# A change to a kernel

A Trainium2 kernel in Tile. Each change is traced through the code before it is run; then its result is given, and at the end why.

## The inputs

From the reference program:

~~~python
D_MODEL = 1024
BATCH = 1
SEQ = 128
DEPTH = 1
DEC_BATCH = 1
DEC_SEQ = 512
PAST_LEN = 128
F32 = jnp.float32
GRID_W = 64
DA_HEADS = 4
DA_HEAD_DIM = 64
DA_WIDTH = DA_HEADS * 2 * DA_HEAD_DIM
ROPE_PAIRS_PER_AXIS = DA_HEAD_DIM // 4
ROPE_BASE = 10000.0
Q_BLOCK = 128
RW_HEADS = 8
RW_HEAD_DIM = 64
RW_WIDTH = RW_HEADS * RW_HEAD_DIM
DECAY_LORA = 64
AAA_LORA = 64
GATE_LORA = 128
RW_COLS = 3 * RW_WIDTH + DECAY_LORA + AAA_LORA + GATE_LORA
RW_LNX_EPS = 64e-5
N_IN = 3 * DA_WIDTH + RW_COLS + 2 * D_MODEL
D_FF = 2816
CONV_W = 3
LN_EPS = 1e-5
ALPHA = (2.0 * DEPTH) ** 0.25
BETA = (8.0 * DEPTH) ** -0.25
kernel_name = 'hybrid_diffattn_birwkv7_prefix_dit_step'
_drawn_inputs = setup_inputs
def setup_inputs(seed: int = 0) -> dict:
    key = jax.random.key(seed)
    ks = iter(jax.random.split(key, 48))
    def nrm(shape, scale):
        return scale * jax.random.normal(next(ks), shape, F32)
    L = DEPTH
    D = D_MODEL
    return {
        'x_prompt': nrm((BATCH, SEQ, D), 1.0),
        'x_sample': nrm((DEC_BATCH, DEC_SEQ, D), 1.0),
        'cache_k': nrm((DEC_BATCH, L, PAST_LEN, DA_HEADS, 2, DA_HEAD_DIM), 1.0),
        'cache_v': nrm((DEC_BATCH, L, PAST_LEN, DA_HEADS, 2 * DA_HEAD_DIM), 1.0),
        'state_rwkv': nrm((DEC_BATCH, L, 2, RW_HEADS, RW_HEAD_DIM, RW_HEAD_DIM), 0.1),
        'c': nrm((DEC_BATCH, D), 1.0),
        'c_ctx': nrm((D,), 1.0),
        'w_ada': nrm((L, D, 6 * D), D ** -0.5),
        'b_ada': nrm((L, 6 * D), 0.02),
        'w_in': nrm((L, D, N_IN), D ** -0.5),
        'rw_mu': jax.random.uniform(next(ks), (L, 2, RW_COLS), F32, 0.0, 0.5),
        'rw_w0': nrm((L, 2, RW_WIDTH), 0.5),
        'rw_w_up': nrm((L, 2, DECAY_LORA, RW_WIDTH), 0.5 * DECAY_LORA ** -0.5),
        'rw_a0': nrm((L, 2, RW_WIDTH), 0.3),
        'rw_a_up': nrm((L, 2, AAA_LORA, RW_WIDTH), AAA_LORA ** -0.5),
        'rw_g_up': nrm((L, GATE_LORA, RW_WIDTH), GATE_LORA ** -0.5),
        'rw_k_k': 0.85 + nrm((L, RW_WIDTH), 0.05),
        'rw_k_a': 1.0 + nrm((L, RW_WIDTH), 0.05),
        'rw_r_k': nrm((L, RW_HEADS, RW_HEAD_DIM), 0.1),
        'rw_lnx_g': 1.0 + nrm((L, RW_WIDTH), 0.05),
        'rw_lnx_b': nrm((L, RW_WIDTH), 0.02),
        'da_lambda': nrm((L, 4, DA_HEAD_DIM), 0.1),
        'da_subln_g': 1.0 + nrm((L, 2 * DA_HEAD_DIM), 0.05),
        'w_o_attn': nrm((L, DA_WIDTH, D), DA_WIDTH ** -0.5),
        'w_o_rwkv': nrm((L, RW_WIDTH, D), RW_WIDTH ** -0.5),
        'w_out': nrm((L, D, D), BETA * D ** -0.5),
        'ln1_g': 1.0 + nrm((L, D), 0.05),
        'ln1_b': nrm((L, D), 0.02),
        'w_up': nrm((L, D, 2 * D_FF), D ** -0.5),
        'conv_w': nrm((L, CONV_W, D_FF), CONV_W ** -0.5),
        'conv_b': nrm((L, D_FF), 0.02),
        'w_down': nrm((L, D_FF, D), BETA * D_FF ** -0.5),
        'ln2_g': 1.0 + nrm((L, D), 0.05),
        'ln2_b': nrm((L, D), 0.02),
    }
def setup_inputs(seed=0):
    import zlib
    import numpy as np
    out = dict(_drawn_inputs(seed))
    spreads = {}
    factors = {'state_rwkv': 8.0,
     'rw_lnx_g': 8.0,
     'rw_lnx_b': 48.707,
     'da_lambda': 2.856,
     'da_subln_g': 8.0,
     'ln1_b': 2.996,
     'conv_b': 8.0,
     'ln2_b': 2.844}
    for name, (base, spread) in spreads.items():
        noise = np.random.default_rng([zlib.crc32(name.encode()), seed]).standard_normal(out[name].shape)
        drawn = base * np.exp(spread * noise) if base else spread * noise
        out[name] = __import__('jax').numpy.asarray(drawn.astype(out[name].dtype))
    for name, factor in factors.items():
        out[name] = (out[name] * factor).astype(out[name].dtype)
    return out
~~~

## The kernel

This version passes the check below. Parts that the changes do not touch are left out, as marked.

~~~python
import math
from contextlib import ExitStack
import numpy as np
import concourse.bass as bass
import concourse.tile as tile
from concourse import mybir
from concourse.masks import make_identity
from concourse._compat import with_exitstack
F32 = mybir.dt.float32
F32R = mybir.dt.float32r
AF = mybir.ActivationFunctionType
ALU = mybir.AluOpType
AX = mybir.AxisListType
PSUM = bass.MemoryType.PSUM
P = 128
TP, TS, T = 128, 512, 640
D = 1024
KB = D // P
DFF = 2816
NJ = DFF // P
ALPHA = 2.0 ** 0.25
LN_EPS = 1e-5
LNX_EPS = 64e-5
LAM_INIT = 0.8 - 0.6 * math.exp(-0.3 * 0)
HALF = T // 2
NCH = 10
CH = 64
FH = 1
QSB = 3
PINL = 0
LATE = (0, 0, 0, 0)
HJ, HR = 99, 6
TA = 0
FILLS = (1, 5, 0, 3, 5)
GROUPS = (5, 5, 5, 7)
XQ, XB, SB, GB = (), 2, 4, 7
ULO = ()
EX = (2, 5)
USM = (0, 1, 2, 3)
GLP = 0
FP = 0
UPB = 1
RXA = 1
TJS = 5
BD = ((1,1),(2,1),(3,1),(4,0),(4,1))
KV = ()
KS = ()
MQ = 0
PRE = 'gvggg'
RNB = ((0, 5),)
ADB = 8
AD = (0, 4, 8, 12, 16, 18, 18, 18, 18)
EVA = (1,2,3)
EVZ = (1, 3)
TP_ = (2,)
TPZ = (2,)
LOP = (0,3)
LOZ = (2,3)
EH = math.exp(-0.5)
@with_exitstack
def tile_layer(ctx, tc, x_prompt, x_sample, cache_k, cache_v, state_rwkv, c, c_ctx, w_ada, b_ada, w_in,
# ... lines 62 to 66 left out
    def chain(prev, bi):
        if prev is not None:
            tc.add_manual_dep(bi.ins, prev.ins.name,
                              mybir.DependencyInfo(mybir.DependencyClass.NoSync, mybir.DependencyReason.DATA),
                              reason="psum group order")
        return bi
    const = ctx.enter_context(tc.tile_pool(name="const", bufs=1))
    wpool = ctx.enter_context(tc.tile_pool(name="wpool", bufs=2))
    psD = ctx.enter_context(tc.tile_pool(name="psD", bufs=2, space=PSUM))
    ident = const.tile([P, P], F32, name="ident")
    make_identity(nc, ident)
    mhalf = const.tile([P, 1], F32, name="mhalf")
# ... lines 79 to 85 left out
    def flat(ap):
        while len(ap.shape) > 1:
            names = " ".join(f"d{i}" for i in range(len(ap.shape)))
            ap = ap.rearrange(f"{names} -> ({names})")
        return ap
    vT = const.tile([P, 288], F32, name="vT")
    def load_vecs(lst, base, pool, queue, **kw):
        tl = pool.tile([P, P], F32, name=f"vrow{base}", **kw)
        r = 0
        for name, ap, n in lst:
            queue.dma_start(out=tl[r:r + n, :], in_=flat(ap).rearrange("(a p) -> a p", p=P))
            vcol[name] = base + r
            r += n
        return tl, r, base
    def turn_vecs(tl, r, base, pool, **kw):
        ps = pool.tile([P, 512], F32, name="ps_v", **kw)
        nc.tensor.transpose(out=ps[:, 0:r], in_=tl[0:r, :], identity=ident[0:r, 0:r])
        nc.vector.tensor_copy(out=vT[:, base:base + r], in_=ps[:, 0:r])
    def vec(name, k=0, n=1):
        return vT[:, vcol[name] + k:vcol[name] + k + n]
    s32 = const.tile([P, KB, 32], F32, name="s32")
    sil = const.tile([P, 2 * KB], F32, name="sil")
    modT = const.tile([P, 48, 2], F32, name="modT")
    mod_dram = tc.dram_tile([2, 6 * D], F32, name="mod_dram")
    def ada_steps(c0, n, load, ps, small):
# ... lines 111 to 113 left out
        def step(kb):
            wa = load(w_ada[kb * P:(kb + 1) * P, c0:c0 + n])
            if bank[0] is None:
                bank[0] = psD.tile([P, 512], F32, name="ps_d")
            elif callable(bank[0]):
                bank[0] = bank[0]()
            ps = bank[0]
            for j in range(4):
                prev[0] = chain(prev[0], nc.tensor.matmul(ps[32 * j:32 * j + 32, 0:wd], s32[:, kb, :], wa[:, j * wd:(j + 1) * wd],
                                start=kb == 0, stop=kb == KB - 1))
        def finish():
            bias, adas, ps = small("ada_b"), small("adas"), bank[0]
            nc.gpsimd.memset(bias, 0.0)
            for v in range(2):
                nc.scalar.dma_start(out=bias[v::32, 0:wd], in_=b_ada[c0:c0 + n].rearrange("(j n) -> j n", n=wd))
            nc.vector.tensor_tensor(out=adas[:, 0:wd], in0=ps[:, 0:wd], in1=bias[:, 0:wd], op=ALU.add)
            for v in range(2):
                (nc.gpsimd if MQ == 1 and n == 512 else nc.sync if MQ == 2 and n == 512 else nc.scalar).dma_start(out=mod_dram[v, c0:c0 + n].rearrange("(j n) -> j n", n=wd), in_=adas[v::32, 0:wd])
            ps2 = psD.tile([P, 512], F32, name="ps_d")
            nj = wd // P
            for jj in range(nj):
                nc.tensor.transpose(out=ps2[:, jj * P:(jj + 1) * P], in_=adas[:, jj * P:(jj + 1) * P], identity=ident)
            nc.vector.tensor_copy(
                out=modT[:, c0 // P:(c0 + n) // P, :].rearrange("p (j jj) v -> p j jj v", j=4),
                in_=ps2[:, 0:wd].rearrange("p (jj j r) -> p j jj r", jj=nj, j=4)[:, :, :, 0:2])
        return [lambda kb=kb: step(kb) for kb in range(KB)] + [finish]
    def ada_pool(pool, n, bufs):
        def load(src):
            wa = pool.tile([P, n], F32, name="wa", tag="wa", bufs=bufs)
            nc.sync.dma_start(out=wa, in_=src)
            return wa
        return load, lambda nm: pool.tile([P, 512], F32, name=nm, tag=nm, bufs=1)
    def mod(vec_i, kb, v):
        return modT[:, vec_i * 8 + kb, v:v + 1]
    SLAB = 4
    pin = tc.keep_in_program_order
    def load_w(src, kb, ncol=P, lo_eng=None, pin=lambda i: i):
        slabs = []
        for s0 in range(0, kb, SLAB):
            n = min(SLAB, kb - s0)
            ws = wpool.tile([P, n, ncol], F32, name="ws", tag="ws", bufs=3)
            pin(nc.sync.dma_start(out=ws, in_=src[s0 * P:(s0 + n) * P, :].rearrange("(k p) n -> p k n", p=P)))
            wh = wpool.tile([P, n, ncol], F32R, name="wh", tag="wh", bufs=3)
            wl = wpool.tile([P, n, ncol], F32R, name="wl", tag="wl", bufs=3)
            nc.scalar.copy(out=wh, in_=ws)
            (lo_eng or nc.gpsimd).tensor_tensor(out=wl, in0=ws, in1=wh.bitcast(F32), op=ALU.subtract)
            slabs.append((s0, n, wh, wl))
        return slabs
    def dense(slabs, kb, xh, xl, evac, extra=0, new=None):
        pss = [None, None]
        for s0, n, wh, wl in slabs:
            for hf in range(2):
                sl = slice(hf * (HALF + extra), extra + (hf + 1) * HALF)
                if s0 == 0:
                    pss[hf] = new() if new else psD.tile([P, 512], F32, name="ps_d")
# ... lines 169 to 176 left out
    def split(hi, lo, src, lo_eng=None):
        nc.scalar.copy(out=hi, in_=src)
        (lo_eng or nc.vector).tensor_tensor(out=lo, in0=src, in1=hi.bitcast(F32), op=ALU.subtract)
# ... lines 180 to 182 left out
    dv = const.tile([P, 14 + 8 + 8 + 4 + 4 + 4 + 1], F32, name="dv")
# ... lines 184 to 189 left out
    hpool = h_ctx.enter_context(tc.tile_pool(name="hpool", bufs=1, side="right"))
    hh = hpool.tile([P, KB, 2 + T], F32R, name="hh")
    hl = hpool.tile([P, KB, 2 + T], F32R, name="hl")
    def project_in(w, evac, scale=1.0, new=None):
        def ev(hf, pd):
            if hf == 0:
                ev.bs = const.tile([P, 2], F32, name="bs", tag="bs", bufs=2)
                nc.vector.tensor_scalar(out=ev.bs, in0=pd[:, 0:2], scalar1=scale, scalar2=None, op0=ALU.mult)
                evac(slice(0, TP), pd[:, 2:2 + TP], ev.bs[:, 0:1])
                evac(slice(TP, HALF), pd[:, 2 + TP:2 + HALF], ev.bs[:, 1:2])
            else:
                evac(slice(HALF, T), pd, ev.bs[:, 1:2])
        dense(w, KB, hh, hl, ev, 2, new)
    W_RW = 1536
    psR = mixin.enter_context(tc.tile_pool(name="psR", bufs=1, space=PSUM))
    def bank(pool, tag, bufs=1):
        return pool.tile([P, 512], F32, name="ps_" + tag, tag=tag, bufs=bufs)
    cb = mixin.enter_context(tc.tile_pool(name="cb", bufs=1))
    mk = cb.tile([P, 2, P], F32, name="mk")
    nc.sync.dma_start(out=mk, in_=masks.rearrange("d p n -> p d n"))
    bl = cb.tile([P, 2, P], F32, name="bl")
    nc.sync.dma_start(out=bl, in_=blocks.rearrange("d p n -> p d n"))
    bones, cmat = bl[:, 0, :], bl[:, 1, :]
    scm = cb.tile([P, NCH, 65], mybir.dt.bfloat16, name="scm")
    nc.gpsimd.memset(scm, 1.0)
    nc.gpsimd.memset(scm[:, :, 0:1], 0.0)
    raw = [cb.tile([P, 644], F32, name=f"raw{i}") for i in range(2)]
    for rt in raw:
        nc.gpsimd.memset(rt, 0.0)
    lw, xw, xa = (cb.tile([P, T], F32R, name=n_) for n_ in ("lw", "xw", "xa"))
    sg = cb.tile([P, T], F32, name="sg")
    with tc.tile_pool(name="start", bufs=1) as sp, tc.tile_pool(name="psS", bufs=2, space=PSUM) as psS:
        xts = [sp.tile([P, 5, 256], F32, name=f"xt{q}") for q in range(4)]
        wst = [sp.tile([P, SLAB, P], F32, name=f"wst{q}") for q in range(4)]
        shb = sp.tile([P, 512], F32, name="shb")
        sh = sp.tile([P, KB, 32], F32, name="sh")
        shh, shl = (sp.tile([P, KB, 32], F32R, name=n_) for n_ in ("shh", "shl"))
        v0 = load_vecs(vecs0, 256, sp, nc.scalar)
        wfh, wfl = (sp.tile([P, KB, 4, P], F32R, name=n_) for n_ in ("wfh", "wfl"))
        wab = [sp.tile([P, KB, 256], F32, name=f"wa{q}") for q in range(6)]
        def load_first(b, blk):
            for s0 in (0, SLAB):
                ws = wst[2 * (b % 2) + s0 // SLAB]
                nc.sync.dma_start(out=ws, in_=w_in[s0 * P:(s0 + SLAB) * P, W_RW + blk * P:W_RW + (blk + 1) * P].rearrange("(k p) n -> p k n", p=P))
                split(wfh[:, s0:s0 + SLAB, b, :], wfl[:, s0:s0 + SLAB, b, :], ws, nc.gpsimd)
        def load_ada1(y, q):
            wa = wab[q] if y else wab[(q + 4) % 6]
            nc.sync.dma_start(out=wa, in_=w_ada[:, D * y + 256 * q:D * y + 256 * q + 256].rearrange("(k p) n -> p k n", p=P))
            return wa
        def ada1(ps, was, turned, dst, bias):
# ... lines 240 to 247 left out
            adas = sp.tile([P, n * P], F32, name="adas", tag=f"adas{n}", bufs=2 if n == 1 else 1)
# ... lines 249 to 256 left out
        def first_dense(b, pss, kbs):
            for hf in range(2):
                sl = slice(2 + hf * HALF, 2 + (hf + 1) * HALF)
                for kb in kbs:
                    for z, (w, x) in enumerate(((wfh, hh), (wfh, hl), (wfl, hh))):
                        nc.tensor.matmul(pss[hf][:, 0:HALF], w[:, kb, b, :], x[:, kb, sl], start=kb == 0 and z == 0, stop=kb == KB - 1 and z == 2)
# ... lines 263 to 272 left out
        pss = [[psD.tile([P, 512], F32, name="ps_d") for _ in range(2)], [bank(psR, "m", 2) for _ in range(2)]]
        for q in range(4):
# ... lines 275 to 278 left out
            ps = psS.tile([P, 512], F32, name="ps_ada", tag="ada")
# ... lines 280 to 299 left out
        ps, ps2 = (psS.tile([P, 512], F32, name="ps_ada", tag="ada") for _ in range(2))
# ... lines 301 to 305 left out
        ps = psS.tile([P, 512], F32, name="ps_ada", tag="ada")
# ... lines 307 to 312 left out
        ps = psS.tile([P, 512], F32, name="ps_ada", tag="ada")
        for b in range(4):
            nc.tensor.transpose(out=ps[:, b * 32:(b + 1) * 32], in_=shb[0:32, b * P:(b + 1) * P], identity=ident[0:32, 0:32])
        bias0 = cb.tile([P, 4, 2], F32, name="bias0")
# ... lines 317 to 330 left out
        firsts = [[psD.tile([P, 512], F32, name="ps_d") for _ in range(2)], [bank(psR, "m", 2) for _ in range(2)]]
# ... lines 332 to 334 left out
    def token_shift(blk, out, pool, first=None, new=None):
        rt = raw[nraw[0] % 2]
        nraw[0] += 1
        def evac(cols, pd, bias):
            o = 1 if cols.start == 0 else 3
            nc.scalar.activation(out=rt[:, o + cols.start:o + cols.stop], in_=pd, func=AF.Identity, bias=bias)
# ... lines 341 to 346 left out
        tmp = pool.tile([P, 650], F32, name="shtmp", tag="f", bufs=FB)[:, 0:642]
# ... lines 348 to 352 left out
    psX = mixin.enter_context(tc.tile_pool(name="psX", bufs=2, space=PSUM))
    nx = [0]
    def newx():
        nx[0] += 1
        return None if len(fills) <= sum(LATE) or nx[0] % 2 == 0 else lambda: psX.tile([P, 512], F32, name="ps_x", tag="x")
    rwctx = ExitStack()
    FB = 8
    rp = rwctx.enter_context(tc.tile_pool(name="rp", bufs=1, reuse_waits="tile"))
    def ft(name, w=T):
        return rp.tile([P, 650], F32, name=name, tag="f", bufs=FB)[:, 0:w]
# ... lines 363 to 373 left out
    R = [dict() for _ in range(4)]
    def rw_a(i):
        cs = slice(i * P, (i + 1) * P)
        upw = cb.tile([P, 2, P], F32, name="upw", tag="upw", bufs=1)
        nc.sync.dma_start(out=upw[0:64], in_=rw_w_up[:, :, cs].rearrange("d k n -> k d n"))
        nc.sync.dma_start(out=upw[64:128], in_=rw_a_up[:, :, cs].rearrange("d k n -> k d n"))
        ups_ = rp.tile([P, 2, 2, P], F32R, name="ups", tag="ups", bufs=UPB)
# ... lines 381 to 384 left out
        gup = cb.tile([P, P], F32, name="gup", tag="gup", bufs=2)
        nc.sync.dma_start(out=gup, in_=rw_g_up[:, cs])
        st_in = cb.tile([64, 2, 2, 64], F32, name="st_in", tag="st_in", bufs=2)
        for d in range(2):
            nc.sync.dma_start(out=st_in[:, d], in_=state_rwkv[d, 2 * i:2 * i + 2].rearrange("h v k -> v h k"))
        r, kr = (rp.tile([P, T], F32, name=n_, tag="rk", bufs=2) for n_ in ("r", "kr"))
        v = rp.tile([P, T], F32, name="v", tag="v", bufs=2)
# ... lines 392 to 395 left out
    def rsqrt_heads(x, op, floor):
        ps = bank(psR, "m", 2)
        for b in range(5):
            nc.tensor.matmul(ps[:, 2 * b:2 * b + 2], x[:, b * P:(b + 1) * P], bones[:, 0:P:64], start=True, stop=True)
        rn = rp.tile([P, 5, 2], F32, name="rn", tag="rn", bufs=2)
        nc.vector.tensor_scalar(out=rn, in0=ps[:, 0:10].rearrange("p (b e) -> p b e", e=2), scalar1=floor, scalar2=None, op0=op)
        for b0, b1 in RNB:
            nc.gpsimd.tensor_tensor(out=rn[:, b0:b1], in0=rn[:, b0:b1], in1=mhalf.unsqueeze(2).broadcast_to([P, b1 - b0, 2]), op=ALU.pow)
        return rn
    def spread(rn):
        rx = ft("rx").rearrange("p (b m) -> p b m", m=P)
        for b0, b1 in RNB:
            (nc.scalar.copy if RXA == 1 else nc.gpsimd.tensor_copy if RXA == 2 else nc.vector.tensor_copy)(
                out=rx[:, b0:b1].rearrange("p b (e m) -> p b e m", e=2), in_=rn[:, b0:b1].unsqueeze(3).broadcast_to([P, b1 - b0, 2, CH]))
        for hf in range(2):
            ps = bank(psR, "m", 2)
            for t0, n, b, o in ((0, 128, 0, 0), (128, 128, 1, 0), (256, 64, 2, 0), (0, 64, 2, 64), (64, 128, 3, 0), (192, 128, 4, 0))[3 * hf:3 * hf + 3]:
                nc.tensor.matmul(ps[:, t0:t0 + n], rx[:, b, :], ident[:, o:o + n], start=True, stop=True)
            yield ps
    PE_ = [nc.vector if ch == "v" else nc.gpsimd for ch in PRE]
    def rw_b(i):
# ... lines 417 to 423 left out
        AR = [rp.tile([P, NCH, 2, CH], F32, name=f"AR{d}", tag=f"ar{d}", bufs=2) for d in range(2)]
        BK = [rp.tile([P, NCH, 2, CH], F32, name=f"BK{d}", tag="bk", bufs=2) for d in range(2)]
        gs = rp.tile([P, 2, 12], F32, name="gs", tag="gs", bufs=2)
# ... lines 427 to 429 left out
        for d in range(2):
            ld = rp.tile([P, NCH, 65], F32, name="ld", tag="f", bufs=FB)
# ... lines 432 to 445 left out
            E = ld
# ... lines 447 to 449 left out
            tm = rp.tile([P, NCH], F32, name="tm", tag="tm", bufs=2)
# ... lines 451 to 459 left out
            md = rp.tile([P, NCH], F32, name="md", tag="md", bufs=2)
# ... lines 461 to 463 left out
            big = rp.tile([P, NCH, 65], F32, name="big", tag="f", bufs=FB)
# ... lines 465 to 488 left out
    def rw_c(i):
        AR, BK, v, vrev = (R[i][k] for k in ("AR", "BK", "v", "vrev"))
        MS = rp.tile([P, 4 * NCH, P], F32, name="MS", tag="ms")
# ... lines 492 to 510 left out
    def rw_d(i):
        BK, v, vrev = (R[i][k] for k in ("BK", "v", "vrev"))
        UV = rp.tile([P, 2, 2, NCH, CH], F32, name="UV", tag="uv")
# ... lines 514 to 522 left out
        BT = rp.tile([P, 2 * NCH, P], F32, name="BT", tag="bt")
# ... lines 524 to 530 left out
    def rw_i(i):
        MS = R[i]["MS"]
        X = rp.tile([104, 32, 32], F32, name="X", tag="st")
        tmp = rp.tile([104, 256], F32, name="tmpx", tag="tmpx")
# ... lines 535 to 563 left out
    def rw_m(i):
        AR, BT, UV, gs, st_in, MS = (R[i][k] for k in ("AR", "BT", "UV", "gs", "st_in", "MS"))
        Y11 = rp.tile([32, 40, 32], F32, name="Y11", tag="bk", bufs=2)
        nc.vector.transpose(out=Y11, in_=MS[0:32, :, 0:32])
        Vt = rp.tile([64, 40, 32], F32, name="Vt", tag="bk", bufs=2)
# ... lines 569 to 582 left out
        ST = rp.tile([P, 2, NCH, CH], F32, name="ST", tag="st")
# ... lines 584 to 588 left out
        FS = rp.tile([P, 2, CH], F32, name="FS", tag="fs")
# ... lines 590 to 600 left out
        def step(ins, rs, state, last):
            ps = bank(psR, "ch", 2)
            r1, pu, pst = (ps[:, 128 * q:128 * q + 128] for q in range(3))
            if state:
# ... lines 605 to 608 left out
                R1 = rp.tile([64, 2, 2, CH], F32, name="R1", tag="r1", bufs=2)
# ... lines 610 to 626 left out
            for k, (d, cc) in enumerate(ins):
# ... lines 628 to 632 left out
                else:
                    S0g = rp.tile([P, CH], F32, name="S0g", tag="s0g", bufs=3)
# ... lines 635 to 641 left out
        fo = rp.tile([64, 2, P], F32, name="fo", tag="tmpx")
# ... lines 643 to 648 left out
    def rw_e(i):
        AR, MS, UV, ST = (R[i][k] for k in ("AR", "MS", "UV", "ST"))
# ... lines 651 to 691 left out
    OB = 4
    AQ = nc.scalar
    PQ = nc.sync
    fl = fctx.enter_context(tc.tile_pool(name="fill", bufs=1, side="right", reuse_waits="tile"))
    rope = fl.tile([P, 2, 72], F32, name="rope")
    nc.sync.dma_start(out=rope, in_=rope_t.rearrange("a p n -> p a n"))
    def turn(eng, x, a):
        x3 = x.rearrange("p (y x) -> p y x", x=64)
        eng.tensor_tensor(out=x3, in0=x3, in1=rope[:, a, 0:8].unsqueeze(2).broadcast_to([P, 8, 64]), op=ALU.mult)
        eng.tensor_tensor(out=x3, in0=x3, in1=rope[:, a, 8:72].unsqueeze(1).broadcast_to([P, 8, 64]), op=ALU.mult)
    def values(n4):
        vt = fl.tile([P, T], F32, name="vt", tag="o", bufs=OB)
        def evac(cols, pd, bias):
            nc.scalar.activation(out=vt[:, cols], in_=pd, func=AF.Identity, bias=bias)
        project_in(load_w(w_in[:, 1024 + n4 * P:1024 + (n4 + 1) * P], KB), evac, new=newx())
        vs = fl.tile([P, 5, P], F32, name="vs", tag="o", bufs=OB)
        for z0, nz in ((0, 4), (4, 1)):
            ps = psD.tile([P, 512], F32, name="ps_d")
# ... lines 710 to 714 left out
    def qk(h, col, out, scale, keyoff):
        w = load_w(w_in[:, col:col + P], KB)
        def evac(cols, pd, bias):
            nc.scalar.activation(out=out[:, cols], in_=pd, func=AF.Identity, scale=scale, bias=bias)
        project_in(w, evac, scale, newx())
        sw = fl.tile([P, TS], F32, name="sw", tag="o", bufs=OB)
        for b in range(4):
            AQ.dma_start(out=sw[32 * b:32 * b + 32, :], in_=out[32 * (b ^ 1):32 * (b ^ 1) + 32, TP:T])
        turn(nc.gpsimd, sw, 1)
        turn(nc.vector, out[:, TP:T], 0)
        nc.vector.tensor_tensor(out=out[:, TP:T], in0=out[:, TP:T], in1=sw, op=ALU.add)
    def qk_head(h):
        def ot(name, dt=F32):
            return fl.tile([P, T], dt, name=name, tag="o", bufs=OB)
        for z, (col, scale) in enumerate(((h * P, 0.125), (512 + h * P, 1.0))):
# ... lines 730 to 732 left out
            if z == 1:
                ck = ot("ck")
                nc.sync.dma_start(out=ck[:, 0:P], in_=cache_k[:, h * P:(h + 1) * P])
                ps = psD.tile([P, 512], F32, name="ps_d")
# ... lines 737 to 750 left out
    def gate(br, n):
        tg = fl.tile([P, T], F32, name="tg", tag="o", bufs=OB)
        col = 3328 + br * D + n * P
        def ev_g(cols, pd, bias):
            nc.scalar.activation(out=tg[:, cols], in_=pd, func=AF.Tanh, scale=0.5, bias=bias)
        late = PINL and len(fills) <= sum(LATE)
        project_in(load_w(w_in[:, col:col + P], KB, **({"pin": pin} if late else {})), ev_g, 0.5, newx())
        AQ.dma_start(out=g_dram[br, n], in_=tg)
    HP = 4000
    def hp(*fs):
        with tc.high_priority(offset=HP):
            for f in fs:
                f()
# ... lines 764 to 767 left out
    def fill(n):
        for f in fills[:n]:
            f()
            done = nf - len(fills)
            del fills[0]
    def pair(i):
        hp(lambda: rw_b(i), lambda: rw_e(i - 1), lambda: rw_c(i), lambda: rw_i(i), lambda: rw_d(i), lambda: rw_m(i), lambda: rw_f(i - 1))
# ... lines 775 to 780 left out
    F = FILLS
# ... lines 782 to 798 left out
    mosp = wctx.enter_context(tc.tile_pool(name="mosp", bufs=1, reuse_waits="tile"))
    actx = ExitStack()
    ap_ = actx.enter_context(tc.tile_pool(name="att", bufs=1, reuse_waits="tile"))
    psA = actx.enter_context(tc.tile_pool(name="psA", bufs=1, space=PSUM, reuse_waits="tile"))
    def abank(tag):
        return psA.tile([P, 512], F32, name=tag, tag=tag)
    lq = ap_.tile([1, 4, 64], F32, name="lq")
    nc.scalar.dma_start(out=lq, in_=da_lambda.rearrange("(o a) k -> o a k", o=1))
    lp = ap_.tile([1, 2, 64], F32, name="lp")
    nc.vector.tensor_tensor(out=lp, in0=lq[:, 0::2, :], in1=lq[:, 1::2, :], op=ALU.mult)
    ls = ap_.tile([1, 2], F32, name="ls")
    nc.vector.tensor_reduce(out=ls, in_=lp, axis=AX.X, op=ALU.add)
    nc.scalar.activation(out=ls, in_=ls, func=AF.Exp)
    l1 = ap_.tile([1, 1], F32, name="l1")
    nc.vector.tensor_tensor(out=l1, in0=ls[:, 1:2], in1=ls[:, 0:1], op=ALU.subtract)
    nc.vector.tensor_scalar(out=l1, in0=l1, scalar1=-LAM_INIT, scalar2=None, op0=ALU.add)
    ones1 = ap_.tile([1, P], F32, name="ones1")
# ... lines 816 to 818 left out
    nlam = ap_.tile([P, 1], F32, name="nlam")
    nc.vector.tensor_copy(out=nlam, in_=ps[:, 0:1])
    def load_head(h):
        qs, kh, kl = [], [], []
        for m in range(2):
            rows = slice(64 * m, 64 * m + 64)
            for lst, nm, w, z, ys, nb in ((qs, "qs", T, 0, (0, 1), QSB), (kh, "ks", T + P, 1, (0, 0), 2 * QSB), (kl, "ks", T + P, 1, (1, 1), 2 * QSB)):
                t_ = ap_.tile([P, w], F32R, name=nm, tag=nm, bufs=nb)
# ... lines 827 to 829 left out
        V = ap_.tile([P, 6, P], F32, name="V", tag="V", bufs=2)
        nc.sync.dma_start(out=V[:, 0:5, :], in_=v_dram[h].rearrange("b p n -> p b n"))
        nc.sync.dma_start(out=V[:, 5, :], in_=cache_v[:, h * P:(h + 1) * P])
        oh = ap_.tile([P, 5, P], F32, name="oh", tag="oh", bufs=2)
        ss = ap_.tile([P, 5], F32, name="ss", tag="ss", bufs=2)
        return V, qs, kh, kl, oh, ss
    def attend(head, t5):
# ... lines 837 to 840 left out
        zz = ap_.tile([P, 2], F32, name="zz", tag="zz", bufs=2)
        for m in range(2):
            S = psA.tile([P, 2, 512], F32, name="S", tag="S", bufs=2)
# ... lines 844 to 847 left out
            mx = ap_.tile([P, 1], F32, name="mx", tag="mx", bufs=2)
            nc.vector.tensor_reduce(out=mx, in_=S[:, :, 0:nh], axis=AX.XY, op=ALU.max, negate=True)
            pt = ap_.tile([P, 2 * nh], F32, name="pt", tag="pt", bufs=4).rearrange("p (z n) -> p z n", z=2)
            nc.scalar.activation(out=pt[:, :, 0:nh], in_=S[:, :, 0:nh], func=AF.Exp, bias=mx, accum_out=zz[:, m:m + 1])
            pz.append(pt)
        rz = ap_.tile([P, 2], F32, name="rz", tag="rz", bufs=2)
# ... lines 854 to 857 left out
        aT = ap_.tile([P, 5 * P], F32, name="aT", tag="aT", bufs=2)
# ... lines 859 to 870 left out
        junk = ap_.tile([P, P], F32, name="junk", tag="junk", bufs=1)
        nc.scalar.activation(out=junk, in_=oh[:, t5, :], func=AF.Square, accum_out=ss[:, t5:t5 + 1])
    def finish_head(h, head):
        oh, ss = head[4:6]
        nc.vector.tensor_scalar(out=ss, in0=ss, scalar1=1.0 / P, scalar2=LN_EPS, op0=ALU.mult, op1=ALU.add)
        nc.gpsimd.tensor_tensor(out=ss, in0=ss, in1=mhalf.broadcast_to([P, 5]), op=ALU.pow)
        nc.vector.tensor_tensor(out=oh, in0=oh, in1=ss.unsqueeze(2).broadcast_to([P, 5, P]), op=ALU.mult)
        Tp = psA.tile([P, 2, 512], F32, name="S", tag="S", bufs=2)
        Tf = Tp.rearrange("p z n -> p (z n)")
        for t5 in range(5):
            nc.tensor.transpose(out=Tf[:, t5 * P:(t5 + 1) * P], in_=oh[:, t5, :], identity=ident)
        nc.scalar.activation(out=mos[0][:, h, :], in_=Tf[:, 0:T], func=AF.Copy, scale=sub8)
        nc.vector.scalar_tensor_tensor(out=mos[1][:, h, :], in0=Tf[:, 0:T], scalar=sub8, in1=mos[0][:, h, :].bitcast(F32),
                                       op0=ALU.mult, op1=ALU.subtract)
    wap = actx.enter_context(tc.tile_pool(name="wap", bufs=1, reuse_waits="tile"))
    mos = [mosp.tile([P, 4, T], F32R, name=f"mo{x}") for x in "hl"]
# ... lines 887 to 890 left out
        for t5 in range(5):
# ... lines 892 to 899 left out
    def load_split(pool, nm, src):
        th, tl = (pool.tile([P, 4, T], F32R, name=nm + x, bufs=1) for x in "hl")
        for q in range(4):
            tf = pool.tile([P, T], F32, name="tf", tag="tf", bufs=2)
            nc.sync.dma_start(out=tf, in_=src[q])
            split(th[:, q, :], tl[:, q, :], tf, nc.gpsimd)
        return th, tl
    def project(pool, br, xs, wo, n):
        tg = pool.tile([P, T], F32, name="tg", tag="tg", bufs=3)
        nc.sync.dma_start(out=tg, in_=g_dram[br, n])
        def ev_o(hf, pd):
            sl = slice(hf * HALF, (hf + 1) * HALF)
            nc.vector.scalar_tensor_tensor(out=tg[:, sl], in0=tg[:, sl], scalar=1.0, in1=pd, op0=ALU.add, op1=ALU.mult)
        dense(load_w(wo[:, n * P:(n + 1) * P], 4), 4, xs[0], xs[1], ev_o)
        return tg
# ... lines 915 to 924 left out
    opool = op_ctx.enter_context(tc.tile_pool(name="opool", bufs=1, side="right", reuse_waits="tile"))
    oph, opl = (opool.tile([P, 7, 4, HALF], F32R, name=f"op{x}") for x in "hl")
    mpool_ctx = ExitStack()
    mpool = mpool_ctx.enter_context(tc.tile_pool(name="mpool", bufs=1, side="right", reuse_waits="tile"))
    mh = mpool.tile([P, KB, T], F32R, name="mh")
    ml = mpool.tile([P, KB, T], F32R, name="ml")
    with tc.tile_pool(name="yp", bufs=2, reuse_waits="tile") as yp:
        for n in range(KB):
            ma = yp.tile([P, T], F32, name="ma", tag="ma", bufs=3)
# ... lines 934 to 939 left out
    tail = ctx.enter_context(tc.tile_pool(name="tail", bufs=1, reuse_waits="tile"))
    zacc = tail.tile([P, 5, D], F32, name="zacc")
    sc2 = tail.tile([P, 2, KB, 2], F32, name="sc2")
# ... lines 943 to 946 left out
    def norm_stats(z, pool):
        st = pool.tile([P, 2, 6], F32, name="bst", tag="bst", bufs=2)
        for b in range(2):
            nc.vector.bn_stats(out=st[:, b, :], in_=z[:, b * 512:(b + 1) * 512])
        return norm_rest(st, pool)
    def norm_rest(st, pool):
        mv = pool.tile([P, 2], F32, name="bmv", tag="bmv", bufs=2)
        nc.vector.bn_aggr(out=mv, in_=st)
        nc.vector.tensor_scalar(out=mv[:, 1:2], in0=mv[:, 1:2], scalar1=LN_EPS, scalar2=None, op0=ALU.add)
        nc.gpsimd.tensor_tensor(out=mv[:, 1:2], in0=mv[:, 1:2], in1=mhalf, op=ALU.pow)
        return mv
    psF = ctx.enter_context(tc.tile_pool(name="psF", bufs=1, space=PSUM, reuse_waits="tile"))
    def five_banks():
        return [psF.tile([P, 512], F32, name=f"acc{t}", tag=f"acc{t}") for t in range(5)]
    def mix_products(ps, t5, wo, k):
        a_h, a_l = mh[:, k, t5 * P:(t5 + 1) * P], ml[:, k, t5 * P:(t5 + 1) * P]
        for q, (lhs, w) in enumerate(((a_h, wo[0]), (a_h, wo[1]), (a_l, wo[0]))):
            nc.tensor.matmul(ps, lhs, w, start=k == 0 and q == 0, stop=k == KB - 1 and q == 2)
    wup = ctx.enter_context(tc.tile_pool(name="wup", bufs=1, reuse_waits="tile"))
    ups = []
    def load_up(j, pool):
        if j:
            for c0 in (j * P, DFF + j * P):
                ws = pool.tile([P, KB, P], F32, name="wu", tag="wu", bufs=4)
                nc.sync.dma_start(out=ws, in_=w_up[:, c0:c0 + P].rearrange("(k p) n -> p k n", p=P))
                ups.extend((ws[:, 0:4, :], ws[:, 4:8, :]))
            return
        for q in range(4):
            k0, c0 = 4 * (q % 2), DFF * (q // 2)
            ws = wpool.tile([P, 4, P], F32, name="ws", tag="ws", bufs=3) if q < 3 else wup.tile([P, 4, P], F32, name="w0")
            pin(nc.sync.dma_start(out=ws, in_=w_up[k0 * P:(k0 + 4) * P, c0:c0 + P].rearrange("(k p) n -> p k n", p=P)))
            ups.append(ws)
    with tc.tile_pool(name="p_out", bufs=1, reuse_waits="tile") as po:
        def gate_half(pool, y):
            gb1 = pool.tile([P, 2, 512], F32, name=f"gb1{y}")
            pin(nc.sync.dma_start(out=gb1, in_=mod_dram[:, 2 * D + 512 * y:2 * D + 512 * y + 512].partition_broadcast(P)))
            return gb1
        def residual(ps, t5, zs, gb1):
            tmp = po.tile([P, 512], F32, name="gm", tag="gm", bufs=2)
            zt = zacc[:, t5, zs]
            nc.vector.scalar_tensor_tensor(out=tmp, in0=ps, scalar=0.5, in1=gb1[:, 0 if t5 == 0 else 1, :], op0=ALU.mult, op1=ALU.mult)
            nc.vector.scalar_tensor_tensor(out=zt, in0=zt, scalar=ALPHA, in1=tmp, op0=ALU.mult, op1=ALU.add)
        zs = slice(0, 512)
        ada_ctx = ExitStack()
        pa = ada_ctx.enter_context(tc.tile_pool(name="p_ada", bufs=1, reuse_waits="tile"))
        def load_ada(src):
            wa = pa.tile([P, 512], F32, name="wa", tag="wa", bufs=ADB)
            pin(nc.sync.dma_start(out=wa, in_=src))
            return wa
        adas = []
        for y in range(2):
            adas += ada_steps(5 * D + 512 * y, 512, load_ada, psF.tile([P, 512], F32, name="ps_ada", tag="extra"),
                              lambda nm: pa.tile([P, P], F32, name=nm, tag=nm, bufs=1))
        accs = five_banks()
# ... lines 1001 to 1011 left out
        for t5 in range(5):
            residual(accs[t5], t5, zs, gb_a)
        ada_ctx.close()
        po2 = ada_ctx.enter_context(tc.tile_pool(name="p_out2", bufs=1, reuse_waits="tile"))
        zs = slice(512, 1024)
        wo = []
        for k in range(KB):
            ws = wpool.tile([P, 512], F32, name="ws", tag="ws", bufs=3)
            pin(nc.sync.dma_start(out=ws, in_=w_out[k * P:(k + 1) * P, zs]))
            hi, lo = ((po if k < 4 else po2).tile([P, 512], F32R, name=f"{n_}{k}") for n_ in ("woh", "wol"))
            split(hi, lo, ws, nc.vector if k in KS else nc.gpsimd)
            wo.append((hi, lo))
        accs = five_banks()
        for t5 in range(5):
# ... lines 1026 to 1032 left out
            hf = po2.tile([P, KB, P], F32, name="hf2", tag="hf2", bufs=2)
            tt = po2.tile([P, 3, 4, 64], F32, name="tt", tag="tt", bufs=2)
            for k0 in (0, 4):
                pt = psD.tile([P, 512], F32, name="ps_d")
                for k in range(4):
                    nc.tensor.transpose(out=pt[:, k * P:(k + 1) * P], in_=z1[:, (k0 + k) * P:(k0 + k + 1) * P], identity=ident)
                for k in range(4):
                    if k in (EVA if t5 < 4 else EVZ):
                        nc.scalar.activation(out=hf[:, k0 + k, :], in_=pt[:, k * P:(k + 1) * P], func=AF.Identity,
                                             scale=sc2[:, 0, k0 + k, v:v + 1], bias=sc2[:, 1, k0 + k, v:v + 1])
                    else:
                        nc.vector.tensor_scalar(out=hf[:, k0 + k, :], in0=pt[:, k * P:(k + 1) * P], scalar1=sc2[:, 0, k0 + k, v:v + 1],
# ... lines 1045 to 1047 left out
            for q, (o, x0, x1) in enumerate(((t1, b12, hf[:, 0:4, 0:64]), (t2, b22, t1), (b12, b22, b12), (t4, t2, b21))):
                (nc.gpsimd if q in (TP_ if t5 < 4 else TPZ) else nc.vector).tensor_tensor(out=o, in0=x0, in1=x1, op=ALU.subtract)
            cols = slice(64 * t5, 64 * t5 + 64)
            for i, (q, n, src) in enumerate(((0, 2, hf.rearrange("p (y k) n -> p y k n", y=2)[:, :, :, 0:64]), (2, 1, b22.unsqueeze(1)),
# ... lines 1052 to 1056 left out
    with tc.tile_pool(name="mlp", bufs=2, reuse_waits="tile") as mp:
        gb2 = mp.tile([P, 2, D], F32, name="gb2", bufs=1)
        nc.scalar.dma_start(out=gb2, in_=mod_dram[:, 5 * D:6 * D].partition_broadcast(P))
        ln_ctx = ExitStack()
        lnp = ln_ctx.enter_context(tc.tile_pool(name="lnp", bufs=1, reuse_waits="tile"))
        more, lnb = [], [None]
        def carry(i):
            if i % 5 == 0:
                lnb[0] = lnp.tile([P, D], F32, name="lnb", tag="lnb")
                nc.scalar.dma_start(out=lnb[0], in_=(ln1_b if i else ln1_g).partition_broadcast(P))
                nc.scalar.activation(out=lnb[0], in_=lnb[0], func=AF.Copy, scale=ALPHA)
            z1 = zacc[:, i % 5, :]
            tc.keep_in_program_order(nc.vector.tensor_tensor(out=z1, in0=z1, in1=lnb[0], op=ALU.add if i > 4 else ALU.mult))
        def row(name):
            return mp.tile([P, 644], F32, name=name, tag="row", bufs=4)
        ur = [mp.tile([P, 644], F32, name=f"ur{i}", bufs=1) for i in range(2)]
        for t_ in ur:
            nc.gpsimd.memset(t_, 0.0)
        def up_weights(j):
            if j:
                load_up(j, mp)
            a11, a12, a21, a22 = ups[4 * j:4 * j + 4]
            s1, s2, s3, s4 = (mp.tile([P, 4, P], F32, name="sums", tag="sums", bufs=SB) for _ in range(4))
            for q, (o, x0, x1, op) in enumerate(((s1, a21, a22, ALU.add), (s2, s1, a11, ALU.subtract),
                                                 (s4, a12, s2, ALU.subtract), (s3, a11, a21, ALU.subtract))):
                (nc.vector if q in USM else nc.gpsimd).tensor_tensor(out=o, in0=x0, in1=x1, op=op)
            ops = []
            for q, a in enumerate((a11, s2, a12, s1, s4, s3, a22)):
                wh, wl = ((more[0] if more and q in XQ else wpool).tile([P, 4, P], F32R, name=n_, tag=n_, bufs=XB if more and q in XQ else 3) for n_ in ("wh", "wl"))
                split(wh, wl, a, nc.vector if q in ULO else nc.gpsimd)
                ops.append((wh, wl))
            return ops
        def ffn_block(j):
# ... lines 1090 to 1092 left out
            s1, u2, u3, s5 = (mp.tile([P, HALF], F32, name=n_, tag="s", bufs=4) for n_ in ("s1", "u2", "u3", "s5"))
            def five(x):
                return x.rearrange("p (b n) -> p b n", n=64)
            def halves(h):
                return ((rt[:, 1 + 64 * h:65 + 64 * h], slice(0, 64)),
                        (rt[:, 131:643].rearrange("p (b n) -> p b n", n=P)[:, :, 64 * h:64 * h + 64], slice(64, HALF)))
            def product(q, b):
                wh, wl = ops[q]
                ps = (psF.tile([P, 512], F32, name="ps_e", tag="extra") if q in EX else psD.tile([P, 512], F32, name="ps_d"))[:, 0:HALF]
                for k in range(4):
                    for z, (w, x) in enumerate(((wh, oph), (wh, opl), (wl, oph))):
                        nc.tensor.matmul(ps, w[:, k, :], x[:, b, k, :], start=k == 0 and z == 0, stop=k == 3 and z == 2)
                return ps
            def gate_out(h, ps, other, op):
                nc.vector.tensor_tensor(out=vt[:, 0:T].rearrange("p (b h n) -> p b h n", h=2, n=64)[:, :, h, :], in0=other, in1=ps, op=op)
            def put(h, other, ps):
                for dst, sl in halves(h):
                    x0, x1 = (other[:, sl], ps[:, sl]) if sl.start == 0 else (five(other[:, sl]), five(ps[:, sl]))
                    nc.vector.tensor_tensor(out=dst, in0=x0, in1=x1, op=ALU.add)
# ... lines 1112 to 1118 left out
            gate_out(1, five(pq), five(s5), ALU.add)
            gate_out(0, five(product(6, 6)), five(u3), ALU.subtract)
            tmp = row("ctmp")[:, 0:642]
            nc.scalar.activation(out=tmp, in_=rt[:, 1:643], func=AF.Identity, scale=vec("cw", NJ + j), bias=vec("cb", j))
            nc.vector.scalar_tensor_tensor(out=tmp, in0=rt[:, 0:642], scalar=vec("cw", j), in1=tmp, op0=ALU.mult, op1=ALU.add)
            nc.vector.scalar_tensor_tensor(out=tmp, in0=rt[:, 2:644], scalar=vec("cw", 2 * NJ + j), in1=tmp, op0=ALU.mult, op1=ALU.add)
            nc.scalar.activation(out=ge[:, 0:TP], in_=tmp[:, 0:128], func=AF.Gelu_apprx_tanh)
            nc.scalar.activation(out=ge[:, TP:T], in_=tmp[:, 130:642], func=AF.Gelu_apprx_tanh)
            nc.vector.tensor_tensor(out=ge, in0=vt[:, 0:T], in1=ge, op=ALU.mult)
            gh = mp.tile([P, T], F32R, name="gh", tag="gh", bufs=GB)
            gl = mp.tile([P, T], F32R, name="gl", tag="gl", bufs=GB)
            split(gh, gl, ge, nc.gpsimd if GLP else None)
            return gh, gl
        def down_one(acc, t5, g, wh, wl, first, last):
            a_h, a_l = g[0][:, t5 * P:(t5 + 1) * P], g[1][:, t5 * P:(t5 + 1) * P]
            nc.tensor.matmul(acc, a_h, wh, start=first, stop=False)
            nc.tensor.matmul(acc, a_h, wl, start=False, stop=False)
            nc.tensor.matmul(acc, a_l, wh, start=False, stop=last)
        def down(j, first, last, g, col, accs):
            ws = wpool.tile([P, 512], F32, name="ws", tag="ws", bufs=3)
            nc.sync.dma_start(out=ws, in_=w_down[j * P:(j + 1) * P, col:col + 512])
            wh, wl = (wpool.tile([P, 512], F32R, name=n_, tag=n_, bufs=3) for n_ in ("wh", "wl"))
            split(wh, wl, ws)
            for t5 in range(5):
                down_one(accs[t5], t5, g, wh, wl, first, last)
        def flush(acc, t5, col, eng):
            f = row("fz")[:, 0:512]
            nc.vector.tensor_tensor(out=f, in0=acc, in1=gb2[:, 0 if t5 == 0 else 1, col:col + 512], op=ALU.mult)
            eng.tensor_tensor(out=zacc[:, t5, col:col + 512], in0=zacc[:, t5, col:col + 512], in1=f, op=ALU.add)
        def finish(t5, acc, st):
            z = zacc[:, t5, :]
            flush(acc, t5, 512, nc.vector)
            nc.vector.bn_stats(out=st[:, 1, :], in_=z[:, 512:1024])
            mv = norm_rest(st, mp)
            nm = mp.tile([P, 1], F32, name="nm", tag="nm", bufs=2)
            nc.vector.scalar_tensor_tensor(out=nm, in0=mv[:, 0:1], scalar=-1.0, in1=mv[:, 1:2], op0=ALU.mult, op1=ALU.mult)
            for y in range(2):
                zs = slice(512 * y, 512 * y + 512)
                if y and t5 == 4:
                    nc.vector.tensor_scalar(out=z[:, zs], in0=z[:, zs], scalar1=mv[:, 0:1], scalar2=mv[:, 1:2], op0=ALU.subtract, op1=ALU.mult)
                else:
                    nc.scalar.activation(out=z[:, zs], in_=z[:, zs], func=AF.Identity, scale=mv[:, 1:2], bias=nm)
                nc.vector.tensor_tensor(out=z[:, zs], in0=z[:, zs], in1=lnb2[:, 0, zs], op=ALU.mult)
                (nc.vector if (t5, y) in BD else nc.gpsimd).tensor_tensor(out=z[:, zs], in0=z[:, zs], in1=lnb2[:, 1, zs], op=ALU.add)
                nc.sync.dma_start(out=y_prompt[:, zs] if t5 == 0 else y_sample[(t5 - 1) * P:t5 * P, zs], in_=z[:, zs])
        groups = GROUPS
        TJ = TJS
        starts = [sum(groups[:i]) for i in range(len(groups))]
        gs = {}
        def block(j):
            gs[j] = ffn_block(j)
            if j < 10:
                carry(j)
            if j == 9:
                ln_ctx.close()
                more.append(ln_ctx.enter_context(tc.tile_pool(name="xp", bufs=1, reuse_waits="tile")))
        block(0)
        for j0, n in zip(starts, groups):
            js = list(range(j0, j0 + n))
            accs = five_banks()
            pending = [j0]
            for j in js[1:]:
                block(j)
                pending.append(j)
                if j != js[-1]:
                    j_ = pending.pop(0)
                    down(j_, j_ == js[0], False, gs[j_], 0, accs)
            for j_ in pending:
                down(j_, j_ == js[0], j_ == js[-1], gs[j_], 0, accs)
            for t5 in range(5):
                flush(accs[t5], t5, 0, nc.gpsimd if FP else nc.vector)
            gs_ = [gs[j] for j in js]
            if js[-1] + 1 < NJ:
                block(js[-1] + 1)
                accs = five_banks()
                for j, g in zip(js, gs_):
                    down(j, j == js[0], j == js[-1], g, 512, accs)
                for t5 in range(5):
                    flush(accs[t5], t5, 512, nc.gpsimd if FP else nc.vector)
                continue
            accs = five_banks()
            op_ctx.close()
            ep = op_ctx.enter_context(tc.tile_pool(name="ep", bufs=1, side="right", reuse_waits="tile"))
            lnb2 = ep.tile([P, 2, D], F32, name="lnb2", bufs=1)
            nc.scalar.dma_start(out=lnb2[:, 0, :], in_=ln2_g.partition_broadcast(P))
            nc.scalar.dma_start(out=lnb2[:, 1, :], in_=ln2_b.partition_broadcast(P))
            sts = []
            for t5 in range(5):
                st = ep.tile([P, 2, 6], F32, name=f"st{t5}", bufs=1)
                nc.vector.bn_stats(out=st[:, 0, :], in_=zacc[:, t5, 0:512])
                sts.append(st)
            for j, g in list(zip(js, gs_))[:n - TJ]:
                down(j, j == js[0], False, g, 512, accs)
            ends = []
            for j, g in list(zip(js, gs_))[n - TJ:]:
                ws = wpool.tile([P, 512], F32, name="ws", tag="ws", bufs=3)
                nc.sync.dma_start(out=ws, in_=w_down[j * P:(j + 1) * P, 512:1024])
                wh, wl = (ep.tile([P, 512], F32R, name=f"{n_}{j}", bufs=1) for n_ in ("wdh", "wdl"))
                split(wh, wl, ws)
                ends.append((g, wh, wl))
            for t5 in range(5):
                for e, (g, wh, wl) in enumerate(ends):
                    down_one(accs[t5], t5, g, wh, wl, False, e == TJ - 1)
                finish(t5, accs[t5], sts[t5])
        ln_ctx.close()
def _constants():
    n = TS
    row = np.repeat(np.arange(n // 64, dtype=np.float32), 64)
    col = np.tile(np.arange(64, dtype=np.float32), n // 64)
    inv = np.float32(10000.0) ** (-np.arange(16, dtype=np.float32) / np.float32(16))
    ang = np.concatenate([row[:, None] * inv, col[:, None] * inv], -1).astype(np.float32)
    cos, sin = np.cos(ang).T, np.sin(ang).T
    cos, sin = np.tile(cos, (4, 1)), np.concatenate([-sin, sin, -sin, sin], 0)
    by_row = (np.arange(P) % 32 < 16)[:, None]
    rope = np.stack([np.concatenate([np.where(by_row, t[:, ::64], 1), np.where(by_row, 1, t[:, :64])], 1) for t in (cos, sin)]).astype(np.float32)
    s = np.arange(64)
    strict = (s[:, None] < s[None, :]).astype(np.float32)
    incl = (s[:, None] <= s[None, :]).astype(np.float32)
    incl_r = ((63 - s)[:, None] >= s[None, :]).astype(np.float32)
    masks = np.stack([np.tile(np.concatenate([strict, incl], 1), (2, 1)), np.tile(np.concatenate([strict, incl_r], 1), (2, 1))])
    bones = np.kron(np.eye(2), np.ones((64, 64))).astype(np.float32)
    blocks = np.stack([bones, np.eye(P, dtype=np.float32) - bones / np.float32(64)]).astype(np.float32)
    return {"rope_t": rope, "masks": masks, "blocks": blocks}
_SHAPES = {
# ... lines 1243 to 1249 left out
_OUTS = [((TP, D), (1, TP, D)), ((TS, D), (1, TS, D)), ((TP, 512), (1, 1, TP, 4, 2, 64)), ((TP, 512), (1, 1, TP, 4, 128)),
         ((2, 8, 64, 64), (1, 1, 2, 8, 64, 64))]
def kernel(**inputs):
    import concourse.bacc as _bacc
    from concourse.bass_utils import run_bass_kernel_spmd as _run
    nc = _bacc.Bacc("TRN2", target_bir_lowering=False, num_devices=1)
    arrays, args = {}, []
    given = {n: np.ascontiguousarray(inputs[n]).reshape(s) for n, s in _SHAPES.items()}
    given.update(_constants())
    for name, a in given.items():
        arrays[f"in_{name}_dram"] = a
        args.append(nc.dram_tensor(f"in_{name}_dram", a.shape, mybir.dt.from_np(a.dtype), kind="ExternalInput").ap())
    for i, (shape, _) in enumerate(_OUTS):
        args.append(nc.dram_tensor(f"out_{i}_dram", shape, F32, kind="ExternalOutput").ap())
# ... lines 1264 to 1268 left out
~~~

## The check

Each version is built for the chip and then run in the instruction-level simulator with its race detector on. The run must end, and the outputs must be finite and agree with the reference within bounds. A version can fail by a data race, a semaphore race, a deadlock, NaN or inf, wrong values, a read of memory that it has not written, or a refusal by the build. The simulator fills memory that was never written with NaN and refuses most reads of bytes that still belong to an earlier tile. Tile gives a tile its slot at its first write; tiles of one tag take their slots in the order in which the code first writes them, while other ready work may be reordered; a deadlock over slots is found when the kernel is built.

## Change 1, to the kernel above

~~~diff
--- before.py
+++ after.py
@@ -41,7 +41,7 @@
 FP = 0
 UPB = 1
 RXA = 1
-TJS = 5
+TJS = 7
 BD = ((1,1),(2,1),(3,1),(4,0),(4,1))
 KV = ()
 KS = ()
@@ -1150,16 +1150,10 @@
             flush(acc, t5, 512, nc.vector)
             nc.vector.bn_stats(out=st[:, 1, :], in_=z[:, 512:1024])
             mv = norm_rest(st, mp)
-            nm = mp.tile([P, 1], F32, name="nm", tag="nm", bufs=2)
-            nc.vector.scalar_tensor_tensor(out=nm, in0=mv[:, 0:1], scalar=-1.0, in1=mv[:, 1:2], op0=ALU.mult, op1=ALU.mult)
             for y in range(2):
                 zs = slice(512 * y, 512 * y + 512)
-                if y and t5 == 4:
-                    nc.vector.tensor_scalar(out=z[:, zs], in0=z[:, zs], scalar1=mv[:, 0:1], scalar2=mv[:, 1:2], op0=ALU.subtract, op1=ALU.mult)
-                else:
-                    nc.scalar.activation(out=z[:, zs], in_=z[:, zs], func=AF.Identity, scale=mv[:, 1:2], bias=nm)
-                nc.vector.tensor_tensor(out=z[:, zs], in0=z[:, zs], in1=lnb2[:, 0, zs], op=ALU.mult)
-                (nc.vector if (t5, y) in BD else nc.gpsimd).tensor_tensor(out=z[:, zs], in0=z[:, zs], in1=lnb2[:, 1, zs], op=ALU.add)
+                nc.vector.scalar_tensor_tensor(out=z[:, zs], in0=z[:, zs], scalar=mv[:, 0:1], in1=lnb2[:, 0, zs], op0=ALU.subtract, op1=ALU.mult)
+                nc.vector.scalar_tensor_tensor(out=z[:, zs], in0=z[:, zs], scalar=mv[:, 1:2], in1=lnb2[:, 1, zs], op0=ALU.mult, op1=ALU.add)
                 nc.sync.dma_start(out=y_prompt[:, zs] if t5 == 0 else y_sample[(t5 - 1) * P:t5 * P, zs], in_=z[:, zs])
         groups = GROUPS
         TJ = TJS
@@ -1218,7 +1212,7 @@
                 ends.append((g, wh, wl))
             for t5 in range(5):
                 for e, (g, wh, wl) in enumerate(ends):
-                    down_one(accs[t5], t5, g, wh, wl, False, e == TJ - 1)
+                    down_one(accs[t5], t5, g, wh, wl, n == TJ and e == 0, e == TJ - 1)
                 finish(t5, accs[t5], sts[t5])
         ln_ctx.close()
 def _constants():
~~~

### Trace

1. The diff, in order.
 - `TJS = 5` becomes 7. Printed uses: `TJ = TJS`, the slices `[:n - TJ]` and `[n - TJ:]`, `e == TJ - 1` and, in the new `down_one` call, `n == TJ`. It sets how many `wdh`/`wdl` tiles pool `ep` holds.
 - In `finish`, tile `nm` (pool `mp`, tag `nm`) and the op writing it go.
 - In `finish`, the ScalarE normalisation, its VectorE variant, the multiply by `lnb2[:, 0]` and the VectorE/GpSimd add become two `scalar_tensor_tensor` ops on `nc.vector`. They touch `zacc`, `mv` and `lnb2`.
 - The `down_one` call takes `first = n == TJ and e == 0` instead of `False`. It touches the five `acc` PSUM banks.

2. The slices. `GROUPS = (5, 5, 5, 7)` gives `starts` 0, 5, 10, 15. Groups one to three have `js[-1] + 1` equal to 5, 10, 15, all below `NJ = 22`, so they run `block(...)`, the 512-column `down` loop and `continue`, and never reach `TJ`. The last group has `js` 15 to 21 and n = 7. `[:n - TJ]` is `[:0]`, empty, so `down` does not run there. `[n - TJ:]` is `[0:]`, all seven. A negative bound would arise only with n below 7, which never gets that far. Each j is used once.

3. Question: with no `down(j, j == js[0], ...)` left, does anything open the accumulation? Per the Trainium skill on PSUM, a group whose first matmul lacks the start flag adds onto stale data wherever a written bit is set, and the earlier column-0 group left bits set in these banks. By hand, t5 = 0: e = 0 has `n == TJ` as 7 == 7, so `first` is True and `start=first` falls on the first of three matmuls. The next two have `start=False`. e = 3 gives False throughout. e = 6 gives `last` True on the third matmul. That is 21 matmuls with one start and one stop, and t5 = 1 to 4 repeat it.

4. Is `n` still 7 at that call? Between the group loop header and the call, the code binds `js`, `accs`, `pending`, `j`, `j_`, `t5`, `gs_`, `ep`, `lnb2`, `sts`, `st`, `g`, `ends`, `ws`, `wh`, `wl`, `e`; the generator uses `n_`. Functions called in between bind their own locals. So `n` keeps the zip value.

5. Can one start clear another group's bits? A start clears its whole 2 KiB bank on the quadrants written. Each `acc{t}` is `[P, 512]` F32, 2048 bytes, one full bank, with its own tag. t5 = 1 starts in a different bank from t5 = 0. No other group is open in either, since the column-0 results are read by `flush` first.

6. Bank reuse. `accs = five_banks()` takes tag `acc{t}` with one buffer, and its first write is now the e = 0 matmul of that t5. The preceding holder is the column-0 tile, read by `flush(accs[t5], t5, 0, nc.vector)` earlier in code order. That flush needs only `gb2`, `zacc` and the `row` tag, none dependent on the second tiles. No cycle over the slot.

7. Space in `ep`. Tiles per partition: `lnb2` 2 * 1024 * 4 = 8192; `st` five of 48 bytes, 240 before padding; `wdh`/`wdl` now 14 of 2048 = 28672. Total 37104 plus small padding, up 8192. `op_ctx.close()` just before frees `oph` and `opl`, each 7 * 4 * 320 * 4 = 35840, together 71680, on the same side. `ep` stays inside that room, so the left-side pools are not pressed.

8. Does reuse of the `opool` bytes bring a hazard? The last readers of `oph`/`opl` are the `product` matmuls of the blocks, the last being block 21, issued before the close. The larger `ep` tiles may overlie more of those bytes, but each first write depends on the release of the old tile, and block 21 needs nothing from `ep`. Ordered, without a loop.

9. Staging slots. Seven `ws` tiles go through tag `ws` with three buffers: 15, 16, 17 take slots, and 18 needs the release of 15. The readers of a `ws` are the two ops of `split(wh, wl, ws)`, ScalarE copy and VectorE subtract, writing `ep` tiles that each have a buffer of their own. Names carry j (`wdh15` to `wdh21`), so no two share a slot. A release never waits for a matmul of the final pass here.

10. The `gh`/`gl` tiles. Tags have `GB = 7`. The final pass reads `gs[15]` to `gs[21]`, exactly seven, and no later block asks for a slot. Holding all seven until t5 = 4 therefore blocks nobody. Group three's tiles (10 to 14) are read in its 512 pass, issued after block 15 and before blocks 16 to 21; block 15 at that point makes six live, within seven.

11. The algebra. `norm_rest` leaves mean in `mv[:, 0:1]` and (var + eps)^-0.5 in `mv[:, 1:2]`. First new op: (z - mean) * g. Second: that * rstd + b. This equals ((z - mean) * rstd) * g + b up to fp32 rounding. `op0` combines `in0` with the scalar in the order z minus mean, as the removed `tensor_scalar` did, so no sign flips. The removed `nm` was only the bias of the removed activation, with no other printed reader.

12. Operand legality. `z[:, zs]`, `lnb2[:, y, zs]` and the output are `[P, 512]` F32 in SBUF; scalars are `[P, 1]` F32 in SBUF. Everything starts at partition 0. The VectorE hang condition needs two SBUF inputs starting in different quadrants; that is absent here. In-place output equals `in0` element for element, with no shifted overlap.

13. Order of the new VectorE ops. The second reads what the first wrote, on one engine. The Trainium skill says the pipeline drain does not make a same-engine read after write safe, so a wait is needed; Tile records the access to `zacc` and generates it. `mv` comes from the GpSimd `pow`, also tracked. The `bn_stats` of both halves precede `mv`, so overwriting half 0 cannot disturb the statistics. The output DMA on `nc.sync` reads `z[:, zs]` after the second op, through the tracked write.

14. `lnb2` is filled by two `nc.scalar.dma_start` loads, one per plane, before `finish`; both planes are read under the same tile. `mv` has two buffers: t5 = 2 reuses the slot of t5 = 0 after its four VectorE reads, which wait on nothing of t5 = 2.

15. Weighing. Partly omitted `ffn_block` lines are untouched and decide nothing here. The riskiest new access is the first matmul into each `acc` bank now that `down` is skipped; `n == TJ and e == 0` closes it. Space is closed by 37104 bytes against 71680 released, and the normalisation is the same formula. The forecast is a pass.

Verdict before the run: it passes the check (chance of passing: 95 in 100).

### Result

The version passed the check. It also gave the right result on a Trainium2 chip.

## Why change 1 passed

A near version read memory that it had not written, or went out of bounds:

~~~text
RuntimeError: Attempt to read data for psum tensor acc0_14408 (id: 704) accessed memory that's potentially conflicting with
  - acc0_13293 (line 960, id: 657)
~~~

From that version to this one:

~~~diff
--- before.py
+++ after.py
@@ -1213,5 +1213,5 @@
             for t5 in range(5):
                 for e, (g, wh, wl) in enumerate(ends):
-                    down_one(accs[t5], t5, g, wh, wl, False, e == TJ - 1)
+                    down_one(accs[t5], t5, g, wh, wl, n == TJ and e == 0, e == TJ - 1)
                 finish(t5, accs[t5], sts[t5])
         ln_ctx.close()
~~~

The place where it could most easily have broken is the accumulation into the last five `acc` banks. `TJS = 7` equals the last entry of `GROUPS`, so `[:n - TJ]` is `[:0]` and the `down(j, j == js[0], False, ...)` loop runs no matmul. In the passing kernel `TJS = 5` left two `down` calls there, and the first, with j equal to `js[0]`, carried `start=True`; that is why `down_one(..., False, e == TJ - 1)` was safe.

Here `n == TJ and e == 0` is 7 == 7 at e = 0, so the first of 21 matmuls per bank starts the group and overwrites.

The near version kept `False`. All 21 matmuls of a bank then lacked the start flag, so the first of them accumulated onto bytes that the new tile had never written. The message shows this: `acc0_14408` is read while its bytes conflict with `acc0_13293`, likely the column-0 accumulator of the same tag, which has one buffer. The deciding rule comes from the PSUM page of the Trainium skill: a group whose first matmul lacks the start flag adds onto whatever is there where the written bit is set. The message agrees: the simulator refuses that read. On a chip the near version would likely add stale sums; not run.

The trace in hindsight. The forecast was right. Step 3 decided it: it saw that no `down` call opens the group any more and counted 21 matmuls with one start; step 4 checked that `n` is still 7. Steps 11 to 13 rightly close the rewritten normalisation. In step 10, "making six live" counts blocks 10 to 14 and block 15, which is correct. The result settles the space and slot doubts of steps 7 to 10 for the build, and the chip run supports the algebra of step 11. Step 15 sets `ffn_block`'s left-out lines aside as untouched, which the diff bears out.

To carry over. When a change to a split point can empty the loop that issued the first matmul of a PSUM group, check that the remaining loop sets the start flag on its own first matmul, once per bank.
